# A change to a kernel

A Trainium2 kernel in Tile. Each change is traced through the code before it is run; then its result is given, and at the end why.

## The inputs

From the reference program:

~~~python
D_MODEL = 2048
BATCH = 1
SEQ = 512
DEPTH = 1
N_MIXERS = 4
N_SWA = (DEPTH + 3) // N_MIXERS
N_RWKV = (DEPTH + 2) // N_MIXERS
N_MLSTM = (DEPTH + 1) // N_MIXERS
N_FOX = DEPTH // N_MIXERS
SWA_HEAD_DIM = 64
SWA_HEADS = D_MODEL // SWA_HEAD_DIM
SWA_KV_HEADS = SWA_HEADS // 8
SWA_GROUP = SWA_HEADS // SWA_KV_HEADS
SWA_WIDTH = SWA_HEADS * SWA_HEAD_DIM
SWA_KV_WIDTH = SWA_KV_HEADS * SWA_HEAD_DIM
SWA_IN = 2 * SWA_WIDTH + 2 * SWA_KV_WIDTH
SWA_WINDOW = 128
SWA_BLOCK = 128
REL_BUCKETS = 32
REL_MAX_DIST = 128
RWKV_HEAD_DIM = 64
RWKV_HEADS = D_MODEL // RWKV_HEAD_DIM
RWKV_DECAY_LORA = 96
RWKV_AAA_LORA = 96
RWKV_N_MIX = 6
MLSTM_HEADS = 8
MLSTM_V_DIM = D_MODEL // MLSTM_HEADS
MLSTM_QK_DIM = MLSTM_V_DIM // 2
MLSTM_QK_WIDTH = MLSTM_HEADS * MLSTM_QK_DIM
MLSTM_V_WIDTH = MLSTM_HEADS * MLSTM_V_DIM
MLSTM_IN = 2 * MLSTM_QK_WIDTH + 3 * MLSTM_V_WIDTH + 2 * MLSTM_HEADS
MLSTM_CHUNK = 128
FOX_HEAD_DIM = 64
FOX_HEADS = D_MODEL // FOX_HEAD_DIM
FOX_BLOCK = 128
def setup_inputs(seed=0):
    out = dict(first_inputs(seed))
    for name, value in second_inputs(seed + 1).items():
        if name != "x":
            out[name + "_2"] = value
    return out
def setup_inputs(seed=0):
    import zlib
    import numpy as np
    out = dict(_drawn_inputs(seed))
    spreads = {}
    factors = {'swa_norm': 4.766,
     'swa_q_gain': 8.0,
     'swa_k_gain': 8.0,
     'swa_sinks': 8.0,
     'attn_norm_w_2': 4.489,
     'diff_subln_w_2': 7.967,
     'mla_q_norm_w_2': 8.0,
     'mla_kv_norm_w_2': 8.0,
     'final_norm_w_2': 2.865}
    for name, (base, spread) in spreads.items():
        noise = np.random.default_rng([zlib.crc32(name.encode()), seed]).standard_normal(out[name].shape)
        drawn = base * np.exp(spread * noise) if base else spread * noise
        out[name] = __import__('jax').numpy.asarray(drawn.astype(out[name].dtype))
    for name, factor in factors.items():
        out[name] = (out[name] * factor).astype(out[name].dtype)
    return out
~~~

## The kernel

This version passes the check below. Parts that the changes do not touch are left out, as marked.

~~~python
from contextlib import ExitStack
import math
import concourse.bass as bass
import concourse.tile as tile
from concourse import mybir
from concourse._compat import with_exitstack
from concourse.masks import make_identity
F32 = mybir.dt.float32
F32R = mybir.dt.float32r
ACTF = mybir.ActivationFunctionType
ALU = mybir.AluOpType
AX = mybir.AxisListType
PSUM = bass.MemoryType.PSUM
DRAM = bass.MemoryType.DRAM
D = 2048
KT = 16
S = 512
NTB = 4
# ... lines 19 to 29 left out
def mixer_kernel(ctx, tc, x, rel_bias, swa_norm, w_in1, q_gain, k_gain, sinks, w_out1,
# ... lines 31 to 68 left out
    def pj():
        return ps_pj.tile([128, 512], F32, tag="pj", name="pj")
# ... lines 71 to 80 left out
    ot1_d = dram.tile([KT, 128, S], F32, name="ot1_d")
    ot2_d = dram.tile([KT, 128, S], F32, name="ot2_d")
# ... lines 83 to 100 left out
    class Weights:
# ... lines 102 to 136 left out
        def high(self, u):
            while self.nu < len(self.units) and self.nu <= u:
                r, o, n = self.units[self.nu]
                while self.nr < len(self.raws) and self.nr <= r + RAWB - 2:
                    self.load(self.nr)
                    self.nr += 1
                h = self.pool.tile([128, 512], F32R, tag="wh", name="wh", bufs=self.wb)
                nc.scalar.activation(out=h[:, :n], in_=self.raw_t[r][:, o:o + n], func=ACTF.Copy)
                self.hl[self.nu] = [h, None]
                self.nu += 1
        def low(self, u):
            while self.nl < len(self.units) and self.nl <= u:
                self.high(self.nl)
                r, o, n = self.units[self.nl]
                h = self.hl[self.nl][0]
                l = self.pool.tile([128, 512], F32R, tag="wl", name="wl", bufs=self.wb)
                nc.vector.tensor_tensor(out=l[:, :n], in0=self.raw_t[r][:, o:o + n], in1=f32(h[:, :n]),
                                        op=ALU.subtract)
                self.hl[self.nl][1] = l
                self.nl += 1
        def get(self, ch, k, kmin=None):
# ... lines 158 to 160 left out
            self.low(u)
            if self.nl < self.nu:
                self.low(min(self.nl, lim))
            else:
                self.high(min(self.nu, lim))
# ... lines 166 to 169 left out
    W = Weights()
    class Flow:
# ... lines 172 to 183 left out
        def run_posts(self):
            while self.posts:
                self.posts.pop(0)()
        def feed(self, pieces):
            self.extra.extend(pieces)
        def run_due(self):
            for d in self.later:
                if d[0] <= 0:
                    self.later.remove(d)
                    self.run_posts()
                    d[1]()
                    return
        def unit(self):
            self.run_posts()
# ... lines 198 to 206 left out
        def plan(self, need, units):
            n = 0
            for nd, fn in self.extra:
                if nd == need:
                    break
                n += 1
            self.rate = n / units
        def pump(self):
            need, fn = self.extra.pop(0)
            assert need is None or need in self.done, need
            self.run_posts()
# ... lines 218 to 222 left out
        def flush_later(self):
            while self.later:
                d = min(self.later, key=lambda d: d[0])
                self.later.remove(d)
                self.run_posts()
                d[1]()
            self.run_posts()
# ... lines 230 to 234 left out
    F = Flow()
    def split(h, l, src, scale=None, src_l=None):
        kw = {} if scale is None else {"scale": scale}
        nc.scalar.activation(out=h, in_=src, func=ACTF.Copy, **kw)
        def low():
            if scale is None:
                nc.vector.tensor_tensor(out=l, in0=src, in1=f32(h), op=ALU.subtract)
            else:
                nc.vector.scalar_tensor_tensor(
                    out=l, in0=src, scalar=scale, in1=f32(h), op0=ALU.mult, op1=ALU.subtract)
        F.post(low)
    def k_order(nk, nb):
# ... lines 247 to 251 left out
        return [(k, b, min(k_ for k_, _ in o[i:])) for i, (k, b) in enumerate(o)]
    def proj_n(ch, nk, lhs, outs, evac):
        for k, b, km in k_order(nk, len(outs)):
            wh, wl = W.get(ch, k, km)
# ... lines 256 to 262 left out
    def proj_t(ch, nk, items, keep=False):
        for k, b, km in k_order(nk, len(items)):
            cols, parts, evac = items[b]
            wh, wl = W.get(ch, k, 0 if keep else km)
# ... lines 267 to 278 left out
    c_kv = W.chunk(w_in1[:, 2048:2560], KT, 1, 512)
    c_q = [W.chunk(w_in1[:, g * 512:(g + 1) * 512], KT, 1, 512) for g in range(4)]
    c_g1 = [W.chunk(w_in1[:, 2560 + c * 512:2560 + (c + 1) * 512], KT, 1, 512) for c in range(4)]
    c_o1 = [W.chunk(w_out1[:, c * 512:(c + 1) * 512], KT, 1, 512) for c in range(4)]
    c_cq = W.chunk(w_in2[:, 4096:4608], KT, 1, 512)
    c_ck = W.chunk(w_in2[:, 4608:4928], KT, 1, 320)
    c_pe = W.chunk(uq3[:, :, 128:192], 4, 1, 512)
    c_m, c_dqk, c_dv = {}, {}, {}
    def reg_m(h):
        q = W.chunk(uq3[:, h, 0:128], 4, 4, 128)
        if h % 2 == 0:
            kv = W.chunk(w_ukv[:, h * 256:(h + 2) * 256], 2, 1, 512)
        else:
            kv = W.chunk(w_ukv[:, h * 256:h * 256 + 128], 2, 2, 128)
        c_m[h] = (q, kv)
    def reg_dqk(h):
        c_dqk[h] = W.chunk(a3[:, 0:2, h * 128:(h + 1) * 128], KT, 2, 256)
    def reg_dv(h):
        c_dv[h] = W.chunk(a3[:, 2, h * 128:(h + 1) * 128], KT, 4, 128)
    reg_dqk(0)
    reg_m(0)
    for h in range(8):
        reg_dv(h)
        if h < 7:
            reg_m(h + 1)
            reg_dqk(h + 1)
    c_g2 = [W.chunk(w_in2[:, o:o + 512], KT, 1, 512) for o in (4928, 5440, 3072, 3584)]
    wo2 = [w_out2[1024:2048], w_out2[0:1024]]
    c_o2 = [[W.chunk(w_[:, c * 512:(c + 1) * 512], 8, 1, 512) for w_ in wo2] for c in range(4)]
    identr = const.tile([128, 128], F32R, name="identr")
    ident = f32(identr)
    mhalf = const.tile([128, 8], F32, name="mhalf")
    ones2 = const.tile([128, 2], F32, name="ones2")
    gcols = const.tile([128, 39], F32, name="gcols")
    nsink = const.tile([128, 32], F32, name="nsink")
    gkq = const.tile([128, 64], F32, name="gkq")
    rb2 = const.tile([128, LK], F32, name="rb2")
    rstd1 = const.tile([128, NTB], F32, name="rstd1")
    rstd2 = const.tile([128, NTB], F32, name="rstd2")
    mrstd = const.tile([128, 1], F32, name="mrstd")
    nlam = const.tile([128, 1], F32, name="nlam")
    G1, G2, GQ, GKV, GSUB = 0, 16, 32, 36, 38
    xa = P("xa", side="left")
    xh1 = xa.tile([128, KT, S], F32R, tag="h", name="xh1")
    xl1 = xa.tile([128, KT, S], F32R, tag="l", name="xl1")
    bvec = rb2[:32, :384]
    xs = P("xs", side="right")
    def load_x(c, parts=1):
        t = xs.tile([128, NTB, 512], F32, tag="x", name="xcol", bufs=3)
        n = 512 // parts
        for i in range(parts):
            o = c * 512 + i * n
            nc.sync.dma_start(out=t[:, :, i * n:(i + 1) * n],
                              in_=x[:, o:o + n].rearrange("(t p) c -> p t c", p=128))
        return t
    grow = xs.tile([39, 128], F32, name="grow")
    def load_g(r, ap):
        n = ap.shape[1] // 128
        nc.sync.dma_start(out=grow[r:r + n, :], in_=ap[0].rearrange("(k p) -> k p", p=128))
    load_g(0, swa_norm)
    xc = [xs.tile([128, NTB, 512], F32, tag="x", name="xcol", bufs=3)]
    for i, (a, b) in enumerate(((0, 128), (128, 256), (256, 512))):
        nc.sync.dma_start(out=xc[0][:, :, a:b], in_=x[:, a:b].rearrange("(t p) c -> p t c", p=128))
        if i % 2 == 0:
            W.load(i // 2)
    W.nr = 2
    warm = xs.tile([128, 1], F32, name="warm")
    nc.gpsimd.memset(warm, 0.0)
    nc.scalar.activation(out=warm, in_=warm, func=ACTF.Exp)
    eye = xs.tile([128, 128], F32, name="eye")
    make_identity(nc, eye)
    nc.vector.memset(mhalf, -0.5)
    nc.vector.memset(ones2, 1.0)
    nc.vector.tensor_copy(out=identr, in_=eye)
    warm_ps = pj().rearrange("p (a b) -> p a b", b=128)
# ... lines 354 to 360 stand in the diff
    ss1 = xs.tile([128, NTB, 4], F32, name="ss1")
    def squares(xcol, c, ss, pool, t):
        junk = pool.tile([128, 512], F32, tag="junk", name="junk", bufs=1)
        nc.scalar.activation(out=junk, in_=xcol[:, t, :], func=ACTF.Square,
                             accum_out=ss[:, t, c:c + 1])
    def x_to_t(xcol, c, i, xh, xl, off, gbase, alt=False):
        k = 4 * c + i
        tp = ps_sc.tile([128, 4, 128], F32, tag="sc", name="xtp") if alt else tpt()
        for t in range(NTB):
            nc.tensor.transpose(tp[:, t, :], xcol[:, t, i * 128:(i + 1) * 128], ident)
        split(xh[:, k, off:off + S], xl[:, k, off:off + S],
              tp.rearrange("p t c -> p (t c)"), gcols[:, gbase + k:gbase + k + 1])
    def row_bcast(dst, col, n=128):
        o = ps_sc.tile([128, 512], F32, tag="sc", name="rbps")
        nc.tensor.matmul(o[:, :n], lhsT=col[:n].to_broadcast([n, 128]), rhs=ident[:n, :n],
                         start=True, stop=True)
        nc.scalar.activation(out=dst, in_=o[:, :n], func=ACTF.Copy)
    kv_ps = [pj() for _ in range(NTB)]
    bd = bm_d[0:1, 0:1]
    def misc_a():
        for r, ap in ((16, attn_norm), (32, qnorm), (36, kvnorm), (38, subln)):
            load_g(r, ap)
        srow = xs.tile([128, 32], F32, name="srow")
        nc.sync.dma_start(out=srow, in_=sinks[0].partition_broadcast(128))
        gq_t = xs.tile([128, 64], F32, name="gq_t")
        gk_t = xs.tile([128, 64], F32, name="gk_t")
        nc.sync.dma_start(out=gq_t, in_=q_gain[0].partition_broadcast(128))
        nc.sync.dma_start(out=gk_t, in_=k_gain[0].partition_broadcast(128))
        relt = xs.tile([32, 32], F32, name="relt")
        hot = xs.tile([32, 384], F32, name="hot")
        outm = xs.tile([32, 384], F32, name="outm")
        nc.sync.dma_start(out=relt, in_=rel_bias)
        nc.sync.dma_start(out=hot, in_=c_hot)
        nc.sync.dma_start(out=outm, in_=c_out)
        lrow = xs.tile([128, 256], F32, name="lrow")
        nc.sync.dma_start(out=lrow, in_=dlam[0].rearrange("a b -> (a b)").partition_broadcast(128))
        return srow, gq_t, gk_t, relt, hot, outm, lrow
    def spread(g):
        nc.sync.dma_start(
            out=bass.AP(tensor=bd.tensor, offset=bd.offset + g * 8 * 128 * 385,
                        ap=[[128 * 385, 8], [385, 128], [1, 383]]),
            in_=bvec[8 * g:8 * g + 8, 0:383].unsqueeze(1).to_broadcast([8, 128, 383]))
    def misc_c():
        gps = tpt()
        nc.tensor.transpose(gps[:, 0, :39], grow, ident[:39, :39])
        nc.vector.tensor_copy(out=gcols[:, 16:39], in_=gps[:, 0, 16:39])
    def misc_b(srow, gq_t, gk_t, relt, hot, outm, lrow):
        nc.vector.tensor_scalar(out=nsink, in0=srow, scalar1=-1.0, scalar2=None, op0=ALU.mult)
        nc.vector.scalar_tensor_tensor(out=gkq, in0=gq_t, scalar=-0.125, in1=gk_t,
                                       op0=ALU.mult, op1=ALU.mult)
        bps = ps_sc.tile([128, 512], F32, tag="sc", name="bps")
        nc.tensor.matmul(bps[:32, :384], lhsT=relt, rhs=hot, start=True, stop=True)
        nc.vector.scalar_tensor_tensor(out=bvec, in0=bps[:32, :384], scalar=-1.0, in1=outm,
                                       op0=ALU.mult, op1=ALU.add)
        spread(0)
        ljunk = xs.tile([128, 64], F32, name="ljunk")
        ldot = xs.tile([128, 2], F32, name="ldot")
        for i in range(2):
            nc.vector.tensor_tensor(out=ljunk, in0=lrow[:, i * 128:i * 128 + 64],
                                    in1=lrow[:, i * 128 + 64:i * 128 + 128], op=ALU.mult)
            nc.vector.tensor_reduce(out=ldot[:, i:i + 1], in_=ljunk, axis=AX.X, op=ALU.add)
        nc.scalar.activation(out=ldot, in_=ldot, func=ACTF.Exp)
        nc.vector.tensor_tensor(out=nlam, in0=ldot[:, 1:2], in1=ldot[:, 0:1], op=ALU.subtract)
        nc.vector.tensor_scalar(out=nlam, in0=nlam, scalar1=-LAM0, scalar2=None, op0=ALU.add)
    sq_done = set()
# ... lines 426 to 433 stand in the diff
            mi = misc_a()
        if k == 10:
# ... lines 436 to 447 stand in the diff
                    squares(xc[q // 4], q // 4, ss1, xs, q % 4)
        if k == 13:
            ssr = xs.tile([128, NTB], F32, name="ssr")
            nc.vector.tensor_reduce(out=ssr, in_=ss1, axis=AX.X, op=ALU.add)
            rsqrt_mean(rstd1, ssr, D)
        F.run_posts()
        for b in range(NTB):
            ah = xh1[:, k, b * 128:(b + 1) * 128]
            al = xl1[:, k, b * 128:(b + 1) * 128]
# ... lines 457 to 462 stand in the diff
    phase({ACT})
    p1 = P("p1", side="right")
    kth = p1.tile([128, 4, S], F32R, name="kth")
    ktl = p1.tile([128, 4, S], F32R, name="ktl")
    vt = [p1.tile([128, 4, 2, 64], F32R, name=f"v{t}") for t in range(NTB)]
    def hstat():
        return p1.tile([128, 8], F32, tag="st", name="st", bufs=4)
    def qn_t():
        return p1.tile([128, 512], F32, tag="qn", name="qn", bufs=4)
    def qs_t():
        return p1.tile([128, 8, 2, 64], F32R, tag="qs", name="qs", bufs=4)
    kn_all = p1.tile([128, 4, 256], F32, tag="p", name="kn_all", bufs=2)
    for t in range(NTB):
        ps = kv_ps[t]
        nc.scalar.activation(out=kn_all[:, t, :], in_=ps[:, 0:256], func=ACTF.Copy, scale=rstd1[:, t:t + 1])
        split(vt[t][:, :, 0, :], vt[t][:, :, 1, :], ps[:, 256:512].rearrange("p (g d) -> p g d", g=4),
              rstd1[:, t:t + 1])
    def k_norm(t):
        kn = kn_all[:, t, :]
        kn3 = kn.rearrange("p (g d) -> p g d", g=4)
        sq = qn_t()
        nc.scalar.activation(out=sq[:, :256], in_=kn, func=ACTF.Square)
        st = hstat()
        nc.vector.tensor_reduce(out=st[:, :4], in_=sq[:, :256].rearrange("p (g d) -> p g d", g=4),
                                axis=AX.X, op=ALU.add)
        rsqrt_mean(st[:, :4], st[:, :4], 64)
        nc.vector.tensor_tensor(out=kn3, in0=kn3, in1=gkq.unsqueeze(1).to_broadcast([128, 4, 64]),
                                op=ALU.mult)
        nc.vector.tensor_tensor(out=kn3, in0=kn3,
                                in1=st[:, :4].unsqueeze(2).to_broadcast([128, 4, 64]), op=ALU.mult)
        kd = qs_t()
        ks = kd.rearrange("p (e g) d c -> p e g d c", e=2)
        for d in range(2):
            nc.scalar.activation(out=ks[:, 0, :, d, :], in_=kn3, func=ACTF.Copy)
        for d in range(2):
            nc.vector.tensor_tensor(out=ks[:, 1, :, d, :], in0=kn3, in1=f32(ks[:, 0, :, d, :]),
                                    op=ALU.subtract)
        def tr(e, dst):
            tp = tpt()
            for g in range(4):
                nc.tensor.transpose(tp[:, g, :].bitcast(F32R),
                                    ks[:, e, g].rearrange("p a b -> p (a b)"), identr)
            if e == 0:
                nc.scalar.activation(out=dst[:, :, t * 128:(t + 1) * 128], in_=tp, func=ACTF.Copy)
            else:
                nc.vector.tensor_copy(out=dst[:, :, t * 128:(t + 1) * 128], in_=tp)
        F.defer(6, lambda: tr(0, kth))
        F.defer(7, lambda: tr(1, ktl))
        if t + 1 < NTB:
            F.defer(8, lambda: k_norm(t + 1))
    F.defer(4, lambda: k_norm(0))
    qts = {}
    biases = {}
    def swa_bias(g):
        for i in range(2):
            b = p1.tile([128, 4, 256], F32, tag="bias", name="bias", bufs=4)
            h0 = 8 * g + 4 * i
            nc.sync.dma_start(
                out=b,
                in_=bass.AP(tensor=bd.tensor, offset=bd.offset + h0 * 128 * 385 + 127,
                            ap=[[384, 128], [128 * 385, 4], [1, 256]]))
            biases[g, i] = b
    def swa_q(g):
        ps = [pj() for _ in range(NTB)]
        def evac(t):
# ... lines 528 to 559 left out
        proj_n(c_q[g], KT, lambda k, b: (xh1[:, k, b * 128:(b + 1) * 128],
                                         xl1[:, k, b * 128:(b + 1) * 128]), ps, evac)
    def swa_pieces():
# ... lines 563 to 611 left out
        def s2(n, kb):
# ... lines 613 to 617 left out
            for b in range(4):
                nc.tensor.transpose(tp[:, b, :], st[n]["p"][:, b, kb * 128:(kb + 1) * 128], ident)
# ... lines 620 to 631 left out
            tmp = p1.tile([64, 4, 128], F32, tag="otmp", name="otmp", bufs=1)
            nc.scalar.activation(out=tmp.rearrange("p a b -> p (a b)"), in_=o[64:128, :], func=ACTF.Copy)
            ot = p1.tile([128, 2, 128], F32, tag="ot", name="ot", bufs=2)
            o4 = o.rearrange("p (k a c) -> p k a c", k=2, a=2)
            t4 = tmp.rearrange("p (k a) c -> p k a c", a=2)
            def fin():
                for a in range(2):
                    nc.vector.tensor_tensor(out=ot[64 * a:64 * a + 64], in0=o4[0:64, :, a, :],
                                            in1=t4[:, :, a, :], op=ALU.add)
                kt0 = h0 // 2
                F.defer(2, lambda: nc.sync.dma_start(
                    out=ot1_d[kt0:kt0 + 2, :, t * 128:(t + 1) * 128].rearrange("k p c -> p k c"), in_=ot))
            F.post(fin)
            del st[n]
        out_p = []
        N = len(items)
        for n in range(N + 2):
            cur = n < N
            need = ("q", items[n][0], items[n][1]) if cur else None
            prev = 1 <= n <= N
            def first(n=n, cur=cur, prev=prev):
                if cur:
                    s1(n, 0)
                if prev:
                    norm(n - 1)
            out_p.append((need, first))
            if n >= 2:
                out_p.append((None, lambda n=n: s3(n - 2)))
            if cur:
                out_p.append((None, lambda n=n: s1(n, 1)))
            if prev:
                out_p.append((None, lambda n=n: s2(n - 1, 0)))
            if prev and items[n - 1][1] > 0:
                out_p.append((None, lambda n=n: s2(n - 1, 1)))
        return out_p
    swa_bias(0)
    F.feed(swa_pieces())
    F.rate = 0.6
    for g in range(4):
        if g < 3:
            F.defer(36, lambda g=g: spread(g + 1))
        swa_q(g)
    def gate_evac(ps, rb, o, c, h, l, pool, wait):
        gs = pool.tile([128, 512], F32, tag="gs", name="gs", bufs=4)
        th = pool.tile([128, 512], F32, tag="th", name="th", bufs=4)
        nc.vector.tensor_tensor(out=gs, in0=ps, in1=rb, op=ALU.mult)
        nc.scalar.activation(out=th, in_=gs, func=ACTF.Tanh, scale=0.5)
        def rest():
            nc.vector.scalar_tensor_tensor(out=gs, in0=th, scalar=1.0, in1=gs, op0=ALU.add, op1=ALU.mult)
            nc.vector.scalar_tensor_tensor(out=gs, in0=o, scalar=c, in1=gs, op0=ALU.mult, op1=ALU.mult)
            split(h, l, gs)
        F.defer(wait, rest)
    og = {}
    def gate1(c):
        ps = [pj() for _ in range(4)]
        def load():
            og["o"] = og["gp"].tile([128, 4, S], F32, tag="oin", name="oin", bufs=2)
            nc.sync.dma_start(out=og["o"], in_=ot1_d[4 * c:4 * c + 4].rearrange("k p c -> p k c"))
        def evac(m):
            if c == 0 and m == 0:
                F.flush()
                P.close("p1")
                og["p"] = P("og1", side="right")
                og["h"] = og["p"].tile([128, KT, S], F32R, name="ogh1")
                og["l"] = og["p"].tile([128, KT, S], F32R, name="ogl1")
                og["gp"] = P("gp1", side="right")
                load()
            k = 4 * c + m
            gate_evac(ps[m], rb2[:, :S], og["o"][:, m, :], 0.5, og["h"][:, k, :], og["l"][:, k, :], og["gp"],
                      7 if c == 0 else 4)
        if c:
            F.defer(20, load)
        proj_t(c_g1[c], KT, [(slice(m * 128, (m + 1) * 128),
                              [(ps[m], lambda k: (xh1[:, k, :], xl1[:, k, :]))],
                              lambda m=m: evac(m)) for m in range(4)])
    for t in range(NTB):
        F.defer(12 + t, lambda t=t: row_bcast(rb2[:, t * 128:(t + 1) * 128], rstd1[:, t:t + 1]))
    F.rate = 1.1
    phase({ACT})
    for c in range(4):
        gate1(c)
    P.close("xa")
    xb = P("xb", side="left")
    xh2 = xb.tile([128, KT, LK], F32R, tag="h", name="xh2")
    xl2 = xb.tile([128, KT, LK], F32R, tag="l", name="xl2")
    XR = {}
    def open_xr():
        F.flush_later()
        P.close("gp1")
        XR["p"] = P("xr", side="right")
        XR["ss"] = XR["p"].tile([128, NTB, 4], F32, name="ss2")
        XR[0] = load_r(0)
        meta_in()
    def load_r(c):
        xr = XR["p"].tile([128, NTB, 512], F32, tag="xr", name="xr", bufs=2)
        nc.sync.dma_start(out=xr, in_=x[:, c * 512:(c + 1) * 512].rearrange("(t p) c -> p t c", p=128))
        return xr
    def meta_in():
        xr_p = XR["p"]
        mt = xr_p.tile([16, D], F32, name="mt")
        nc.sync.dma_start(out=mt, in_=meta)
        mss = xr_p.tile([16, 1], F32, name="mss")
        mjunk = xr_p.tile([16, D], F32, name="mjunk")
        def rest():
            nc.scalar.activation(out=mjunk, in_=mt, func=ACTF.Square, accum_out=mss)
            rsqrt_mean(mrstd[:16], mss, D, rows=16)
            mps = ps_tp.tile([128, KT, 16], F32, tag="tp", name="mps")
            for k in range(KT):
                nc.tensor.transpose(mps[:, k, :], mt[:, k * 128:(k + 1) * 128], ident[:16, :16])
            mg = xr_p.tile([128, KT, 16], F32, name="mg")
            nc.vector.tensor_tensor(
                out=mg, in0=mps, in1=gcols[:, G2:G2 + 16].unsqueeze(2).to_broadcast([128, KT, 16]),
                op=ALU.mult)
            split(xh2[:, :, 0:16], xl2[:, :, 0:16], mg)
            row_bcast(rb2[:, 0:16], mrstd, 16)
        F.defer(20, rest)
    def out1(c):
        if c:
            XR[c] = load_r(c)
        ps = [pj() for _ in range(NTB)]
        def evac(t):
            xr_p, ss2, xr = XR["p"], XR["ss"], XR[c]
            nc.vector.tensor_tensor(out=xr[:, t, :], in0=ps[t], in1=xr[:, t, :], op=ALU.add)
            squares(xr, c, ss2, xr_p, t)
            if t == NTB - 1:
                for i in range(4):
                    F.defer(4 + 2 * i, lambda i=i: x_to_t(xr, c, i, xh2, xl2, META, G2))
                if c == 3:
                    F.defer(13, finish)
                F.defer(14, lambda: nc.sync.dma_start(
                    out=x1_d[:, c * 512:(c + 1) * 512].rearrange("(t p) c -> p t c", p=128), in_=xr))
        def finish():
            ssr2 = XR["p"].tile([128, NTB], F32, name="ssr2")
            nc.vector.tensor_reduce(out=ssr2, in_=XR["ss"], axis=AX.X, op=ALU.add)
            rsqrt_mean(rstd2, ssr2, D)
            F.defer(6, lambda: [row_bcast(rb2[:, 16 + t * 128:16 + (t + 1) * 128], rstd2[:, t:t + 1])
                                for t in range(NTB)])
        proj_n(c_o1[c], KT, lambda k, b: (og["h"][:, k, b * 128:(b + 1) * 128],
# ... lines 770 to 776 left out
    def tok(k, b):
        c = slice(META + b * 128, META + (b + 1) * 128)
# ... lines 779 to 813 left out
    cq_ps = [pj() for _ in range(NTB)]
    def cq_evac(t):
# ... lines 816 to 828 left out
        if t == NTB - 1:
            for k in range(4):
                def tr(k=k):
                    tp = tpt()
                    for t_ in range(NTB):
                        nc.tensor.transpose(tp[:, t_, :], cqn[:, t_, k * 128:(k + 1) * 128], ident)
# ... lines 835 to 837 left out
    proj_n(c_cq, KT, tok, cq_ps, cq_evac)
    ck_ps = [pj() for _ in range(NTB)]
# ... lines 840 to 876 left out
    def ck_tr(k):
# ... lines 878 to 880 left out
        for t in range(NTB):
            nc.tensor.transpose(tp[:, t, :], ckn[:, t, k * 128:(k + 1) * 128], ident)
        c = slice(k * LK + META, (k + 1) * LK)
        split(B2["ckh"][:, c], B2["ckl"][:, c], tp.rearrange("p a b -> p (a b)"), g)
        tp = ps_sc.tile([128, 512], F32, tag="sc", name="cktp")
        nc.tensor.transpose(tp[:, :16], ckn[:16, 4, k * 128:(k + 1) * 128], ident[:16, :16])
        c = slice(k * LK, k * LK + META)
# ... lines 888 to 904 left out
    proj_n(c_ck, KT, tok_m, [p_[:, :320] for p_ in ck_ps + [ck_m]], ck_evac)
    pe_ps = [pj() for _ in range(NTB)]
# ... lines 907 to 947 left out
    def halves(src):
        return [lambda k: src(k, slice(0, HALF)), lambda k: src(k, slice(HALF, LK))]
    def xk(k, c):
        return xh2[:, k, c], xl2[:, k, c]
    def ckx(k, c):
        c = slice(k * LK + c.start, k * LK + c.stop)
        return B2["ckh"][:, c], B2["ckl"][:, c]
    heads = {}
    def mla_proj(h):
# ... lines 957 to 964 left out
        pq = pj()
        proj_t(cq_, 4, [(slice(0, 128), [(pq, lambda k: (B2["cqh"][:, k, :], B2["cql"][:, k, :]))],
                         lambda: split(qh, ql, pq))])
        pk = [pj(), pj()]
        hv = halves(ckx)
        def kev():
            for i in range(2):
                c = slice(i * HALF, (i + 1) * HALF)
                split(kh[:, c], kl[:, c], pk[i][:, :HALF], -1.0)
        proj_t(ckv, 2, [(slice(0, 128), [(pk[i][:, :HALF], hv[i]) for i in range(2)], kev)], keep=h % 2 == 0)
        if h % 2 == 0:
# ... lines 976 to 980 left out
            for b0 in (0, 2, 4):
                pv = pj()
                nb = min(2, 5 - b0)
                for b in range(b0, b0 + nb):
                    o = pv[:, (b - b0) * 256:(b - b0 + 1) * 256].rearrange("p (a c) -> p a c", a=2)
                    for k in range(2):
                        wh, wl = W.get(ckv, k, 0)
                        wh = wh.rearrange("p (a c) -> p a c", a=2)[:, :, 128:]
                        wl = wl.rearrange("p (a c) -> p a c", a=2)[:, :, 128:]
                        if b < 4:
                            ah, al = ckx(k, slice(b * 128, (b + 1) * 128))
                        else:
                            c = slice(2 * LK + 64 * k, 2 * LK + 64 * k + 64)
# ... lines 994 to 1005 left out
    def diff_qk(h):
        half = [slice(0, 64), slice(64, 128)]
        pq = pj()
        pk = [pj(), pj()]
# ... lines 1010 to 1025 left out
        def kev():
            ks = heads["d", h][2]
            t = wide()
            for i in range(2):
                c = slice(i * HALF, (i + 1) * HALF)
# ... lines 1031 to 1033 left out
        proj_t(c_dqk[h], KT, [
            (slice(0, 128), [(pq, lambda k: xk(k, slice(META, LK)))], qev),
            (slice(128, 256), [(pk[i][:, :HALF], hv[i]) for i in range(2)], kev)])
    def diff_v(h):
        p2 = B2["p2"]
        pk = [pj(), pj()]
        hv = halves(xk)
        def ev():
            t = wide()
            for i in range(2):
                c = slice(i * HALF, (i + 1) * HALF)
# ... lines 1045 to 1050 left out
            def tr():
                tp = tpt()
                for b in range(4):
                    nc.tensor.transpose(tp[:, b, :], t[:, b * 128:(b + 1) * 128], ident)
                split(vh[:, 0:4].rearrange("p a b -> p (a b)"), vl[:, 0:4].rearrange("p a b -> p (a b)"),
                      tp.rearrange("p a b -> p (a b)"))
            def tr2():
                tp = tpt()
                nc.tensor.transpose(tp[:64, 0, :], te, ident)
# ... lines 1060 to 1066 left out
        proj_t(c_dv[h], KT, [(slice(0, 128), [(pk[i][:, :HALF], hv[i]) for i in range(2)], ev)])
# ... lines 1068 to 1071 left out
    def attn_pieces():
# ... lines 1073 to 1075 left out
        def s1(n, comp):
# ... lines 1077 to 1084 left out
            qs = slice(j * 128, (j + 1) * 128)
# ... lines 1086 to 1089 left out
            for pi, (a, b) in enumerate(parts):
                sc = ps_sc.tile([128, 512], F32, tag="sc", name="sc2")
                o = sc[:, :b - a]
                if diff:
                    r = slice(64 * comp, 64 * comp + 64)
# ... lines 1095 to 1125 left out
        def s2(n):
# ... lines 1127 to 1136 left out
            if j == 0:
                z = slice(col(3, 256), col(3, 384))
# ... lines 1139 to 1142 left out
            for kb in range(j + 1):
                nc.tensor.transpose(tp[:, kb, :], p[:, kb * 128:(kb + 1) * 128], ident)
# ... lines 1145 to 1150 left out
        def s2b(n):
# ... lines 1152 to 1161 left out
            nc.tensor.transpose(tp[:64, 0, :], pe, ident)
            split(hd["pbh"], hd["pbl"], tp[:64, 0, :].rearrange("p (j c) -> p j c", j=4)[:, :, 16:32])
        def s3(kind, h, part):
# ... lines 1165 to 1170 left out
            for kb in ((0, 1), (2, 3))[part]:
                q0 = min(kb, 2) * 128
                c = slice(col(kb, q0), col(kb, S))
                mm(o[:, q0:], vh[:, kb, :], pth[:, c], kb == 0, False)
                mm(o[:, q0:], vh[:, kb, :], ptl[:, c], False, False)
                mm(o[:, q0:], vl[:, kb, :], pth[:, c], False, False)
            if part == 0:
                return
            oc = o.rearrange("p (j c) -> p j c", j=4)[:, :, 112:128]
            mm(oc, vh[:64, 4, :], pbh, False, False)
            mm(oc, vh[:64, 4, :], pbl, False, False)
            mm(oc, vl[:64, 4, :], pbh, False, True)
            F.done.add(("s3", kind, h))
            ot = wide()[:, :S]
            nc.scalar.activation(out=ot, in_=o, func=ACTF.Copy)
            if kind == "d":
                sq = B2["p2"].tile([128, LK], F32, tag="p", name="sq2", bufs=4)
                nc.scalar.activation(out=sq[:, :S], in_=ot, func=ACTF.Square)
                hd["sq"] = sq
            F.defer(3, lambda: nc.sync.dma_start(out=ot2_d[h + (8 if kind == "m" else 0)], in_=ot))
        def s4(h):
            sq = st["d", h]["sq"]
            sp = ps_sc.tile([128, 512], F32, tag="sc", name="sqs")
            for j in range(4):
                nc.tensor.matmul(sp[:, 2 * j:2 * j + 2], lhsT=sq[:, j * 128:(j + 1) * 128], rhs=ones2,
                                 start=True, stop=True)
            def fin():
                ssq = small("ssq", bufs=2)
                nc.vector.tensor_copy(out=ssq, in_=sp[:, 0:8].rearrange("p (a b) -> p a b", b=2)[:, :, 0])
                rsqrt_mean(B2["rsub"][:, 4 * h:4 * h + 4], ssq, 128)
            F.post(fin)
        out_p = []
        N = len(items)
        for n in range(N + 3):
            cur = items[n] if n < N else None
            prev = items[n - 1] if 1 <= n <= N else None
            old = items[n - 2] if 2 <= n <= N + 1 else None
            older = items[n - 3] if n >= 3 else None
            def first(n=n, cur=cur, prev=prev):
                if cur:
                    s1(n, 0)
                if prev:
                    norm(n - 1)
            out_p.append(((cur[0], cur[1]) if cur else None, first))
            hend = old and old[2] == 3
            if hend:
                out_p.append((None, lambda o=old: s3(o[0], o[1], 0)))
            if cur and cur[0] == "d":
                out_p.append((None, lambda n=n: s1(n, 1)))
            if hend:
                out_p.append((None, lambda o=old: s3(o[0], o[1], 1)))
            if prev:
                out_p.append((None, lambda n=n: s2(n - 1)))
                if prev[2] == 3:
                    out_p.append((None, lambda n=n: s2b(n - 1)))
            if older and older[2] == 3 and older[0] == "d":
                out_p.append((None, lambda o=older: s4(o[1])))
        return out_p
    phase({ACT})
    F.feed(attn_pieces())
    F.rate = 0.0
    F.defer(28, open_p2)
    diff_qk(0)
    mla_proj(0)
    for h in range(8):
        F.plan(("d", h), 15)
        diff_v(h)
        if h < 7:
            F.plan(("m", h + 1), 34 + 4 + 2 + 3 * (h % 2))
            mla_proj(h + 1)
            diff_qk(h + 1)
    G = {}
    def sub_rows():
        tp = tpt()
        nc.tensor.transpose(tp[:32, 0, :], B2["rsub"], ident)
        rsr = const.tile([32, 128], F32, name="rsr")
        nc.vector.tensor_copy(out=rsr, in_=tp[:32, 0, :])
        nc.sync.dma_start(out=rs_d, in_=rsr)
    def gate2(c):
        ps = [pj() for _ in range(4)]
        def load():
            gp = G["gp"]
            r0 = (4 * c + 8) % 16
            G["o"] = gp.tile([128, 4, S], F32, tag="oin", name="oin2", bufs=2)
            nc.sync.dma_start(out=G["o"], in_=ot2_d[r0:r0 + 4].rearrange("k p c -> p k c"))
            if c >= 2:
                G["r"] = gp.tile([128, 4, S], F32, tag="rsb", name="rsb", bufs=1)
                for m in range(4):
                    src = rs_d[4 * (r0 + m):4 * (r0 + m) + 4, :].rearrange("a b -> (a b)")
                    nc.sync.dma_start(out=G["r"][:, m, :], in_=src.partition_broadcast(128))
                o, r = G["o"], G["r"]
                for m in range(4):
                    F.defer(16 + 3 * m, lambda m=m: nc.vector.tensor_tensor(
                        out=o[:, m, :], in0=o[:, m, :], in1=r[:, m, :], op=ALU.mult))
        def evac(m):
            if c == 0 and m == 0:
                F.flush()
                sub_rows()
                P.close("ms", "p2", "p2c")
                ogp = P("og2", side="right")
                G["h"] = ogp.tile([128, KT, S], F32R, name="ogh2")
                G["l"] = ogp.tile([128, KT, S], F32R, name="ogl2")
                G["sw"] = ogp.tile([128, 1], F32, name="sw")
                nc.vector.tensor_scalar(out=G["sw"], in0=gcols[:, GSUB:GSUB + 1],
                                        scalar1=(1.0 - LAM0) * 0.5, scalar2=None, op0=ALU.mult)
                G["gp"] = P("gp2", side="right")
                load()
            k = 4 * c + m
            row = (k + 8) % 16
            gate_evac(ps[m], rb2[:, META:], G["o"][:, m, :], G["sw"] if row < 8 else 0.5,
                      G["h"][:, k, :], G["l"][:, k, :], G["gp"], 7 if c == 0 else 4)
        if c:
            F.defer(20, load)
        proj_t(c_g2[c], KT, [(slice(m * 128, (m + 1) * 128),
                              [(ps[m], lambda k: xk(k, slice(META, LK)))],
                              lambda m=m: evac(m)) for m in range(4)])
    F.plan(None if False else ('end',), 60)
    phase({ACT})
    for c in range(4):
        gate2(c)
    P.close("xb")
    fin = P("fin", side="left")
    hf = fin.tile([128, NTB, D], F32, name="hf")
    fb = fin.tile([128, D], F32, name="fb")
    ss3 = fin.tile([128, NTB, 5], F32, name="ss3")
    sr3 = fin.tile([128, NTB], F32, name="sr3")
    nc.sync.dma_start(out=fb, in_=fnorm.partition_broadcast(128))
    def open_ring():
        F.flush_later()
        P.close("gp2")
        W.pool, W.wb = P("wr", side="right"), KT
    def out2(c):
        cs = slice(c * 512, (c + 1) * 512)
        def evac(t, o, a, b):
            d = hf[:, t, a:b]
            nc.vector.tensor_tensor(out=d, in0=o, in1=d, op=ALU.add)
            junk = fin.tile([128, 512], F32, tag="junk", name="junk", bufs=2)
            i = c if b - a == 512 else 3 + (a - 1536) // 256
            nc.scalar.activation(out=junk[:, :b - a], in_=d, func=ACTF.Square, accum_out=ss3[:, t, i:i + 1])
            if b == D:
                last(t, 4 if b - a == 512 else 5)
            nc.vector.tensor_tensor(out=d, in0=d, in1=fb[:, a:b], op=ALU.mult)
        def last(t, n):
            s1 = sr3[:, t:t + 1]
            nc.vector.tensor_reduce(out=s1, in_=ss3[:, t, :n], axis=AX.X, op=ALU.add)
            rsqrt_mean(s1, s1, D)
            F.defer(2, lambda: scale(t, s1))
        def scale(t, s1):
            for q in range(4):
                d = hf[:, t, q * 512:(q + 1) * 512]
                if q % 2:
                    nc.scalar.activation(out=d, in_=d, func=ACTF.Copy, scale=s1)
                    nc.sync.dma_start(out=out[t * 128:(t + 1) * 128, (q - 1) * 512:(q + 1) * 512],
                                      in_=hf[:, t, (q - 1) * 512:(q + 1) * 512])
                else:
                    nc.vector.tensor_scalar(out=d, in0=d, scalar1=s1, scalar2=None, op0=ALU.mult)
        def part(o, k, t, km, a, b):
            wh, wl = W.get(c_o2[c][k // 8], k % 8, km - k // 8 * 8)
            wh, wl = wh[:, a:b], wl[:, a:b]
            r = slice(t * 128, (t + 1) * 128)
            ah, al = G["h"][:, k, r], G["l"][:, k, r]
            mm(o, ah, wh, k == 0, False)
            mm(o, ah, wl, False, False)
            mm(o, al, wh, False, k == KT - 1)
            if k == KT - 1:
                evac(t, o, c * 512 + a, c * 512 + b)
            F.unit()
        if c < 3:
            ps = [pj() for _ in range(NTB)]
            for k, t, km in k_order(KT, NTB):
                part(ps[t], k, t, km, 0, 512)
            return
        for t, a, b in [(0, 0, 512), (1, 0, 512), (2, 0, 512), (3, 0, 256), (3, 256, 512)]:
            o = pj()
            for k in range(KT):
                part(o[:, :b - a], k, t, 0, a, b)
    for c in range(4):
        cs = slice(c * 512, (c + 1) * 512)
        nc.sync.dma_start(out=hf[:, :, cs], in_=x1_d[:, cs].rearrange("(t p) c -> p t c", p=128))
    F.defer(14, open_ring)
    for c in range(4):
        out2(c)
    F.flush_later()
    phase(None)
    P.close("fin", "wr", "og2", "ps_tp", "ps_sc", "ps_pj", "w", "const", "dram")
def _constants():
    import numpy as np
    f = np.float32
    dist = np.arange(128)
    df = np.maximum(dist, 1).astype(f)
    large = 16 + (np.log(df / f(16)) / f(math.log(8.0)) * f(16)).astype(np.int32)
    bucket = np.where(dist < 16, dist, np.minimum(large, 31))
    hot = np.zeros((32, 384), f)
    outm = np.full((32, 384), BIG, f)
    for d in range(128):
        hot[bucket[d], 255 - d] = 1.0
        outm[:, 255 - d] = 0.0
    rel = np.arange(128)[:, None] + 400 - np.arange(LK)[None, :]
    relm = np.where(rel >= 0, rel, BIG).astype(f)
    mask = np.where(rel >= 0, 0.0, BIG).astype(f)
    inv = (np.float64(10000.0) ** (-np.arange(32) / 32.0)).astype(f)
    ang = (np.arange(LK, dtype=f)[:, None] * inv[None, :]).astype(np.float64)
    return [("hot", hot), ("outm", outm), ("rel", relm), ("mask", mask),
            ("cos", np.cos(ang).astype(f)), ("sin", np.sin(ang).astype(f))]
_INS = ["x", "rel_bias", "swa_norm", "swa_w_in", "swa_q_gain", "swa_k_gain", "swa_sinks", "swa_w_out",
        "meta_tokens_2", "attn_norm_w_2", "w_in_2", "diff_lambda_2", "diff_subln_w_2",
        "mla_q_norm_w_2", "w_uq_2", "mla_kv_norm_w_2", "w_ukv_2", "w_out_2", "final_norm_w_2"]
def kernel(**inputs):
    import numpy as _np
    import concourse.bacc as _bacc
    import concourse.tile as _tile
    from concourse import mybir as _mybir
    from concourse.bass_utils import run_bass_kernel_spmd as _run
    nc = _bacc.Bacc("TRN2", target_bir_lowering=False, num_devices=1)
    arrays, args = {}, []
    pairs = [(n, _np.ascontiguousarray(inputs[n])) for n in _INS] + _constants()
    for name, a in pairs:
        arrays[f"in_{name}_dram"] = a
        args.append(nc.dram_tensor(f"in_{name}_dram", a.shape, _mybir.dt.from_np(a.dtype), kind="ExternalInput").ap())
    args.append(nc.dram_tensor("out_0_dram", (1, 512, 2048), _mybir.dt.float32, kind="ExternalOutput").ap())
    with _tile.TileContext(nc) as tc:
        mixer_kernel(tc, *args)
    r = _run(nc, [arrays], core_ids=[0])
    return r.results[0]["out_0_dram"]
~~~

## The check

Each version is built for the chip and then run in the instruction-level simulator with its race detector on. The run must end, and the outputs must be finite and agree with the reference within bounds. A version can fail by a data race, a semaphore race, a deadlock, NaN or inf, wrong values, a read of memory that it has not written, or a refusal by the build. The simulator fills memory that was never written with NaN and refuses most reads of bytes that still belong to an earlier tile. Tile gives a tile its slot at its first write; tiles of one tag take their slots in the order in which the code first writes them, while other ready work may be reordered; a deadlock over slots is found when the kernel is built.

## Change 1, to the kernel above

~~~diff
--- before.py
+++ after.py
@@ -354,7 +354,7 @@
     def warm_up(n):
         for i in range(n):
             nc.tensor.transpose(warm_ps[:, i % 4, :], ident, ident)
-    warm_up(14)
+    warm_up(11)
     gps = tpt()
     nc.tensor.transpose(gps[:, 0, :16], grow[:16], ident[:16, :16])
     nc.vector.tensor_copy(out=gcols[:, 0:16], in_=gps[:, 0, :16])
@@ -426,8 +426,10 @@
     for c in range(1, 3):
         xc.append(load_x(c))
     x_to_t(xc[0], 0, 0, xh1, xl1, 0, G1)
+    W.high(0)
+    F.run_posts()
+    W.low(0)
     x_to_t(xc[0], 0, 1, xh1, xl1, 0, G1, True)
-    F.run_posts()
     for k in range(KT):
         if k == 2:
             xc.append(load_x(3))
@@ -436,12 +438,13 @@
             misc_b(*mi)
         if k == 11:
             misc_c()
+        F.run_posts()
         W.get(c_kv, k)
         wh, wl = W.get(c_kv, k)
         nx = k + 2
-        if nx < KT:
+        if 2 < nx < KT:
             x_to_t(xc[nx // 4], nx // 4, nx % 4, xh1, xl1, 0, G1, nx % 2 == 1)
-        if k < 12:
+        if 0 < k < 12:
             for q in ((k * 4) // 3, (k * 4) // 3 + 1):
                 if q < 16 and q not in sq_done:
                     sq_done.add(q)
@@ -457,6 +460,8 @@
             mm(kv_ps[b], ah, wh, k == 0, False)
             mm(kv_ps[b], ah, wl, False, False)
             mm(kv_ps[b], al, wh, False, k == KT - 1)
+            if k == 0 and b == 1:
+                x_to_t(xc[0], 0, 2, xh1, xl1, 0, G1)
             if b % 2:
                 W.get(c_kv, k)
     P.close("xs")
~~~

### Trace

1. The diff, hunk by hunk.
 - Hunk 1: `warm_up(14)` becomes `warm_up(11)`. It touches `warm_ps`, one `pj` PSUM tile.
 - Hunk 2: between the first two `x_to_t` calls it adds `W.high(0)`, `F.run_posts()` and `W.low(0)` (tags "wh" and "wl", `xl1[:, 0]`). The `F.run_posts()` after the second call goes.
 - Hunk 3: `F.run_posts()` is added ahead of `W.get`. The look-ahead guard becomes `2 < nx < KT`. The squares guard becomes `0 < k < 12`, which governs writes of `ss1`.
 - Hunk 4: at k = 0, b = 1, `x_to_t(xc[0], 0, 2, ...)` is issued among the `kv_ps` matmuls.

2. Warm-up: does a part of `warm_ps` lose its writer? With i = 0..10, `i % 4` still takes 0, 1, 2 and 3, so all four 128-column parts are written. Only repeats are dropped. This closes.

3. Weights: is `W.high(0)` legal that early?
 - `W.load(0)` and `W.load(1)` were issued (i = 0 and i = 2), and `W.nr = 2` records them.
 - `high(0)` allocates "wh", writes it with a ScalarE Copy from `raw_t`, and sets `nu` to 1.
 - `low(0)` calls `self.high(0)`, which does nothing because `self.nu <= u` is 1 <= 0. It then writes "wl" from the raw data and `h`, and sets `nl` to 1.
 - `W.get(c_kv, 0)` later finds both. The order of units is unchanged, so "wh" and "wl" tiles are still first written in unit order. This closes.

4. Posts: does each `xl1[:, k]` get its low part before the matmuls read it?
 - k = 0: `x_to_t(..., 0, ...)` posts its low, and the new `F.run_posts()` issues it.
 - k = 1: `x_to_t(..., 1, ..., True)` posts its low, and the `F.run_posts()` ahead of `W.get` at k = 0 issues it.
 - k = 2: posted inside k = 0 after b = 1. The next `F.run_posts()`, at the latest the one at the top of k = 1, issues it before k = 2.
 - k = 3: issued at trip k = 1, since nx = 3 satisfies `2 < nx`. The last is nx = 15 at k = 13.
 All sixteen k are covered: 0 and 1 ahead of the loop, 2 in hunk 4, 3..15 by the guard. This closes.

5. Hunk 4 and PSUM: can the transposes disturb open accumulation? The Trainium skill's PSUM page says a `first_mm` clears `has_written` over the whole bank on the quadrants written. `kv_ps` comes from `pj()`, while `tp` comes from `tpt()`, a separate tile, and two live PSUM tiles never share a bank under Tile. The operands `xcol[:, t, 256:384]` lie inside `xc[0]`, whose third DMA covers columns 256:512. This closes.

6. Squares: does every cell of `ss1` (128 x 4 x 4) still get a writer? The only writer is `squares(xc[q // 4], q // 4, ss1, xs, q % 4)`, with `accum_out=ss[:, t, c:c + 1]`. The q pair is `(k * 4) // 3` and the next number.
 - k = 0: q = 0, 1. This trip is now excluded.
 - k = 1: 4 // 3 = 1, so q = 1, 2.
 - k = 2: 8 // 3 = 2, so q = 2, 3.
 - k = 3: q = 4, 5. k = 4: q = 5, 6. k = 5: q = 6, 7.
 - k = 6: q = 8, 9. k = 11: 44 // 3 = 14, so q = 14, 15.
 q = 1 is picked up at k = 1, but q = 0 comes only from k = 0, because `(k * 4) // 3` is at least 1 for k >= 1. So `ss1[:, 0, 0]` is never written.

7. Is there another writer? `ss1` is allocated just ahead of `squares`. The diff context shows the squares loop whole, and the only other call of `squares` takes `ss2`. No memset of `ss1` is printed.

8. The reader: at k = 13, `nc.vector.tensor_reduce(out=ssr, in_=ss1, axis=AX.X, op=ALU.add)` reads all four c for t = 0, hence the unwritten column. Its bytes belong to `xs`, a pool opened in the prologue. The simulator holds NaN there, or an earlier tile's data if one owned them. Left alone, NaN would pass through `rsqrt_mean(rstd1, ssr, D)` into `rstd1[:, 0:1]` and scale the K and V rows of token tile 0. The read itself comes first.

9. Ranking. Steps 2 to 5 close. The missing q = 0 occurs on every schedule, because it is a skipped loop trip and not an ordering. The forecast is that the reduction of `ss1` at k = 13 reads a column that nothing wrote. This is met as a read of unwritten memory.

Verdict before the run: it reads memory that it has not written, or goes out of bounds (chance of passing: 2 in 100).

### Result

The version read memory that it had not written, or went out of bounds.

~~~text
RuntimeError: Attempt to read data for sbuf tensor ss1_134 (id: 25) accessed memory that's partially uninitialized
~~~

## Trying a fix

Step 6 found this fault: with trip k = 0 excluded by `0 < k < 12`, q = 0 has no trip left. The message's `ss1_134` is `ss1`, and "partially uninitialized" fits its one unwritten column, `ss1[:, 0, 0:1]`. The repair lets trip k = 1 take q = 0, 1 and 2.

~~~diff
--- before.py
+++ after.py
@@ -446,5 +446,5 @@
             x_to_t(xc[nx // 4], nx // 4, nx % 4, xh1, xl1, 0, G1, nx % 2 == 1)
         if 0 < k < 12:
-            for q in ((k * 4) // 3, (k * 4) // 3 + 1):
+            for q in range((k * 4) // 3 if k > 1 else 0, (k * 4) // 3 + 2):
                 if q < 16 and q not in sq_done:
                     sq_done.add(q)
~~~

Trips k = 1 to 11 now issue every q from 0 to 15 once, `sq_done` dropping repeats, so all 16 columns of `ss1` are written ahead of the reduction at k = 13. Trip 0 stays free of squares. Trip 1 issues three squares through the single `junk` slot, on one engine and in order, with no new tile tag. The remaining risk is a fault of the earlier transposes or weight units that the first one hid. Chance of passing: 94 in 100.

The patched version passed the check.

The run confirms that the write of q = 0 was all the check lacked: it got past the reduction and ended with outputs within bounds; the patched version was not run on a chip. The patch cures the fault and keeps trip 0 free of squares, at the price of three squares on trip 1. No other printed place needs mending. The change's hunks passed together; none is proven alone.

## Why change 1 failed

The deciding rule is that every byte which an instruction such as this reduction reads must have been written; it comes from the check and the message. The missing index comes from the code. Before the change `if k < 12:` let trip k = 0 run, and that trip supplied q = 0.

A chip would meet the fault as well: by the code, the sum for token tile 0 would take in whatever that column held, and `rstd1[:, 0:1]` scales K and V from it (not run).

The trace in hindsight. Step 6 decided it, and its recount holds; step 8 named the very read that the check refused. Step 7 is wrong that the diff shows the squares loop whole: hunk 3 ends at `sq_done.add(q)`, and the call of `squares` stands in the printed kernel; its conclusion is not touched. Step 8 left open whether the bytes held NaN or an earlier tile's data; the message, which says uninitialized, settles that for the checker. The first run stopped at `ss1`; the pass of the patched version bears out the closings of steps 2 to 5 together, not one by one. Step 3 rested partly on left-out lines, the body of `load` and the start of `get`; step 5 rested on `tpt()`, whose definition is not printed.

To carry over. When a guard removes a trip from a loop that spreads work over an index formula, list the indices of the remaining trips and check that every element which a later instruction reads is still written ahead of that read.
